# A change to a kernel

A Trainium2 kernel in Tile for eight cores. Each change is traced through the code before it is run; then its result is given, and at the end why.

## The inputs

From the reference program:

~~~python
D_MODEL = 1024
BATCH = 1
SEQ = 1024
DEPTH = 1
N_Q_HEADS = 8
N_KV_HEADS = 2
HEAD_DIM = 64
Q_GROUP = N_Q_HEADS // N_KV_HEADS
ATT_WIDTH = N_Q_HEADS * HEAD_DIM
KV_WIDTH = N_KV_HEADS * HEAD_DIM
WINDOW = 128
ATT_BLOCK = 128
SGU_WIDTH = D_MODEL // 2
SGU_GROUPS = 8
SGU_GROUP_DIM = SGU_WIDTH // SGU_GROUPS
SGU_CHUNK = 128
N_BRANCHES = 2
IN_WIDTH = ATT_WIDTH + 2 * KV_WIDTH + 2 * SGU_WIDTH + N_BRANCHES * D_MODEL
D_FF = 256 * ((8 * D_MODEL // 3 + 255) // 256)
CONV_WIDTH = 3
NORM_EPS = 1e-6
NEG_INF = -1e30
kernel_name = "hybrid_gated_swa_sgu_convffn"
_drawn_inputs = setup_float32
def setup_float32(seed: int = 0) -> dict:
    key = jax.random.key(0)
    ks = jax.random.split(key, 20)
    f32 = jnp.float32
    def nrm(k, shape, scale):
        return jax.random.normal(k, shape, f32) * scale
    return {
        "x": nrm(ks[0], (BATCH, SEQ, D_MODEL), 1.0),
        "mix_norm": 1.0 + nrm(ks[1], (DEPTH, D_MODEL), 0.05),
        "w_in": nrm(ks[2], (DEPTH, D_MODEL, IN_WIDTH), D_MODEL ** -0.5),
        "q_norm": 1.0 + nrm(ks[3], (DEPTH, HEAD_DIM), 0.05),
        "k_norm": 1.0 + nrm(ks[4], (DEPTH, HEAD_DIM), 0.05),
        "sinks": nrm(ks[5], (DEPTH, N_Q_HEADS), 0.5),
        "sgu_norm": 1.0 + nrm(ks[6], (DEPTH, SGU_WIDTH), 0.05),
        "w_s": nrm(ks[7], (DEPTH, SGU_GROUPS, SGU_CHUNK, SGU_CHUNK), SGU_CHUNK ** -0.5),
        "b_s": 1.0 + nrm(ks[8], (DEPTH, SGU_GROUPS, SGU_CHUNK), 0.1),
        "w_oa": nrm(ks[9], (DEPTH, ATT_WIDTH, D_MODEL), ATT_WIDTH ** -0.5),
        "w_ob": nrm(ks[10], (DEPTH, SGU_WIDTH, D_MODEL), SGU_WIDTH ** -0.5),
        "w_out": nrm(ks[11], (DEPTH, D_MODEL, D_MODEL), D_MODEL ** -0.5),
        "ffn_norm": 1.0 + nrm(ks[12], (DEPTH, D_MODEL), 0.05),
        "w_up": nrm(ks[13], (DEPTH, D_MODEL, 2 * D_FF), D_MODEL ** -0.5),
        "conv_w": nrm(ks[14], (DEPTH, CONV_WIDTH, 2 * D_FF), CONV_WIDTH ** -0.5),
        "conv_b": nrm(ks[15], (DEPTH, 2 * D_FF), 0.02),
        "w_down": nrm(ks[16], (DEPTH, D_FF, D_MODEL), D_FF ** -0.5),
    }
def setup_float32(seed=0):
    import zlib
    import numpy as np
    out = dict(_drawn_inputs(seed))
    spreads = {}
    factors = {'q_norm': 7.881, 'k_norm': 8.0, 'sinks': 200.0, 'sgu_norm': 4.398, 'conv_b': 4.12}
    for name, (base, spread) in spreads.items():
        noise = np.random.default_rng([zlib.crc32(name.encode()), seed]).standard_normal(out[name].shape)
        drawn = base * np.exp(spread * noise) if base else spread * noise
        out[name] = __import__('jax').numpy.asarray(drawn.astype(out[name].dtype))
    for name, factor in factors.items():
        out[name] = (out[name] * factor).astype(out[name].dtype)
    return out
def setup_inputs():
    return {k: jnp.asarray(v).astype(jnp.bfloat16) for k, v in setup_float32(0).items()}
~~~

## The kernel

This version passes the check below. Lines that stand in the diff are not repeated here, as marked.

~~~python
import numpy as np
import ml_dtypes
from concourse import bass, mybir
from concourse.kernels.custom_comms.operand import get_peer_info
from concourse.libnrt import ArmIdentity
G = [list(range(8))]
ARMS = [ArmIdentity(k, n=128) for k in range(128)]
PA = {a.logical: a.pa for a in ARMS}
BF = mybir.dt.bfloat16
F32 = mybir.dt.float32
A = mybir.AluOpType
# ... lines 12 to 17 stand in the diff
    return ap.broadcast_to(shape)
def input_shard_spec():
    return {}
def _consts():
    bf = ml_dtypes.bfloat16
    i = np.arange(128)
    ident = np.eye(128)
    m_own = (i[:, None] <= i[None, :]).astype(np.float32)
    m_prev = 1.0 - m_own
    slopes = 2.0 ** -(np.arange(8) + 1.0)
    qc = np.stack([-slopes[None, :] * i[:, None], np.broadcast_to(slopes, (128, 8))], -1)
    kc = np.stack([np.ones((128, 2)), np.broadcast_to(i[:, None], (128, 2))], -1)
    big = np.concatenate([ident, m_own, m_prev, qc.reshape(128, 16), kc.reshape(128, 4)], 1)
    prev = np.zeros((8, 128, 2, 2))
    prev[..., 0] = 1.0
    prev[:, :, :, 1] = (i - 128.0)[None, :, None]
    prev[0, :, :, 1] = -1e30
    mask = (i[None, :] <= i[:, None]).astype(np.int32)
    ind = np.zeros((8, 4, 128))
    for g in range(8):
        ind[g, g // 2, (g % 2) * 64:(g % 2) * 64 + 64] = 1.0
    return big.astype(bf), prev.reshape(1024, 4).astype(bf), mask, ind.reshape(8, 512).astype(bf)
def kernel(tc, ins, outs):
    nc = tc.nc
    out = outs[0]
    big_h, prev_h, mask_h, ind_h = _consts()
    big_d = nc.inline_tensor(big_h, name="c_big")
    prev_d = nc.inline_tensor(prev_h, name="c_prev")
    mask_d = nc.inline_tensor(mask_h, name="c_mask")
    ind_d = nc.inline_tensor(ind_h, name="c_ind")
    x = ins["x"][0]
    w_in = ins["w_in"][0].rearrange("(a p) f -> p a f", p=128)
    w_oa = ins["w_oa"][0].rearrange("(a p) f -> p a f", p=128)
    w_ob = ins["w_ob"][0].rearrange("(a p) f -> p a f", p=128)
    w_o = ins["w_out"][0].rearrange("(a p) f -> p a f", p=128)
    w_up = ins["w_up"][0].rearrange("(a p) f -> p a f", p=128)
    w_dn = ins["w_down"][0].rearrange("(a p) f -> p a f", p=128)
# ... lines 55 to 68 stand in the diff
        m_own = big[:, 128:256]
        m_prev = big[:, 256:384]
        prm0 = sb.tile([16, 128], BF, name="prm0")
# ... lines 72 to 79 stand in the diff
        nc.scalar.dma_start(out=gqk[:, 0:1], in_=ins["q_norm"][0].rearrange("(d o) -> d o", o=1))
        nc.scalar.dma_start(out=gqk[:, 1:2], in_=ins["k_norm"][0].rearrange("(d o) -> d o", o=1))
        mask = sb.tile([128, 128], mybir.dt.int32, name="mask")
        nc.scalar.dma_start(out=mask[:], in_=mask_d[:, :])
        snk = sb.tile([128, 8], BF, name="snk")
        nc.scalar.dma_start(out=snk[:], in_=bc(ins["sinks"][:, :], 0, 128))
        sgg = sb.tile([128, 512], BF, name="sgg")
        nc.scalar.dma_start(out=sgg[:], in_=bc(ins["sgu_norm"][:, :], 0, 128))
        ind = sb.tile([8, 4, 128], BF, name="ind")
# ... lines 89 to 105 stand in the diff
                                  in_=cw[t, v][bass.ds(half, 1)].rearrange("o (i f) -> (o i) f", f=128))
# ... lines 107 to 187 stand in the diff
            nc.scalar.activation(ksq[:], kv4[:, :, 0:2, :], AF.Square)
# ... lines 189 to 206 stand in the diff
            nc.vector.tensor_reduce(qss[:], qsq[:], AX.X, A.add)
            qrs = sb.tile([128, 8], F32, name="qrs")
# ... lines 209 to 242 stand in the diff
                    nc.tensor.matmul(so[:, hh * 128:(hh + 1) * 128], qT[:, h, :], kT[:, g, 1, :], start=True, stop=True)
                sp3 = sp[:].rearrange("p (h t) -> p h t", h=4)
                nc.vector.copy_predicated(sp3, bc(mask[:].unsqueeze(1), 1, 4), so[:].rearrange("p (h t) -> p h t", h=4))
                mx = sb.tile([128, 4], F32, name=f"mx{g}")
                nc.vector.tensor_reduce(mx[:], sp3, AX.X, A.max)
                nc.vector.tensor_tensor(mx[:], mx[:], snf[:, hs], A.max)
                nc.vector.tensor_scalar(negm[:, hs], mx[:], -1.0, None, A.mult)
                nc.vector.tensor_tensor(es[:, hs], snf[:, hs], mx[:], A.subtract)
                for hh in range(4):
# ... lines 252 to 365 stand in the diff
                for t in range(4):
                    nc.tensor.matmul(tp[:, t * 128:(t + 1) * 128], x2b[:, (n * 4 + t) * 128:(n * 4 + t + 1) * 128], dg[:], start=True, stop=True)
                tp3 = tp[:].rearrange("p (a t) -> p a t", a=4)
                nc.vector.tensor_tensor(hsend[:, n * 4:n * 4 + 4, :], tp3[:, :, 126:128],
# ... lines 370 to 376 stand in the diff
                    send(arm, L + 1, hal[:], hsend[:].rearrange("p a t -> p (a t)"), s_hal)
# ... lines 378 to 400 stand in the diff
                                         scale=pv[:, c + 4 * NFF:c + 4 * NFF + 1])
# ... lines 402 to 416 stand in the diff
                    nc.tensor.matmul(ob[ci][:], gT[:, 0, k, :], wd[0, k][:, a:b], start=k == 0, stop=False)
            for ci, (a, b) in enumerate(CH):
                o = ob[ci][:]
                for k in range(NFF):
# ... lines 421 to 427 stand in the diff
                    if r == 0:
                        cc.wait_inc(s_o[ci], sum(inc(L + j, L) for j in range(8)), acquire=[evs[ci][:]])
                        nc.sync.dma_start(out=out[0].rearrange("(r p) f -> p r f", r=8)[:, :, a:b], in_=evs[ci][:])
~~~

## The check

Each version is built for the chip and then run in the instruction-level simulator with its race detector on. The run must end, and the outputs must be finite and agree with the reference within bounds. A version can fail by a data race, a semaphore race, a deadlock, NaN or inf, wrong values, a read of memory that it has not written, or a refusal by the build. The simulator fills memory that was never written with NaN and refuses most reads of bytes that still belong to an earlier tile. Tile gives a tile its slot at its first write; tiles of one tag take their slots in the order in which the code first writes them, while other ready work may be reordered; a deadlock over slots is found when the kernel is built.

## Change 1, to the kernel above

~~~diff
--- before.py
+++ after.py
@@ -12,6 +12,9 @@
 AF = mybir.ActivationFunctionType
 AX = mybir.AxisListType
 NFF = 11
+LIM = 6
+CH = [(0, 512), (512, 768), (768, 1024)]
+GCH = [(0, 4), (4, 8), (8, 11)]
 def bc(ap, dim, n):
     shape = list(ap.shape)
     shape[dim] = n
@@ -55,14 +58,26 @@
     pid = nc.sync.partition_id()
     prv = (pid + 7) % 8
     half = pid % 2
-    with tc.sbuf_pool(name="sb", bufs=1) as sb, tc.sbuf_pool(name="wp", bufs=15) as wp, \
+    other = (half + 1) % 2
+    ptn = (pid + 9 - 2 * half) % 8
+    E = mybir.EngineType
+    SYNC = mybir.DependencyInfo(mybir.DependencyClass.Sync, mybir.DependencyReason.SCHED_ONLY)
+    with tc.sbuf_pool(name="sb", bufs=1) as sb, tc.sbuf_pool(name="wp", bufs=17) as wp, \
             tc.psum_pool(name="ps", bufs=8) as ps:
         def bank(dt=F32, n=512):
             return ps.tile([128, n], dt, name="bank", tag="bank")
+        loads = []
+        def ld(out, in_):
+            i = nc.sync.dma_start(out=out, in_=in_)
+            if len(loads) >= LIM:
+                tc.add_manual_dep(i.ins, loads[-LIM].ins.name, SYNC, reason="bounded queue")
+            loads.append(i)
         xo = sb.tile([128, 1024], BF, name="xo")
         xp = sb.tile([128, 1024], BF, name="xp")
-        nc.sync.dma_start(out=xo[:], in_=x[bass.ds(pid * 128, 128), :])
-        nc.sync.dma_start(out=xp[:], in_=x[bass.ds(prv * 128, 128), :])
+        xq = sb.tile([128, 1024], BF, name="xq")
+        ld(xo[:], x[bass.ds(pid * 128, 128), :])
+        ld(xp[:], x[bass.ds(prv * 128, 128), :])
+        kpc = sb.tile([128, 4], BF, name="kpc")
         big = sb.tile([128, 404], BF, name="big")
         nc.scalar.dma_start(out=big[:], in_=big_d[:, :])
         ident = big[:, 0:128]
@@ -72,8 +87,6 @@
         prm = sb.tile([88, 128], BF, name="prm")
         nc.scalar.dma_start(out=prm0[0:8, :], in_=ins["mix_norm"][0].rearrange("(a f) -> a f", f=128))
         nc.scalar.dma_start(out=prm0[8:16, :], in_=ins["ffn_norm"][0].rearrange("(a f) -> a f", f=128))
-        kpc = sb.tile([128, 4], BF, name="kpc")
-        nc.sync.dma_start(out=kpc[:], in_=prev_d[bass.ds(pid * 128, 128), :])
         cw = ins["conv_w"][0].rearrange("t (v h f) -> t v h f", v=2, h=2)
         cb = ins["conv_b"][0].rearrange("(v h f) -> v h f", v=2, h=2)
         gqk = sb.tile([64, 2], BF, name="gqk")
@@ -89,17 +102,42 @@
         nc.scalar.dma_start(out=ind[:], in_=ind_d[:, :].rearrange("g (t c) -> g t c", t=4))
         bsp = sb.tile([8, 128], BF, name="bsp")
         nc.scalar.dma_start(out=bsp[:], in_=ins["b_s"][0])
+        def wtile(shape):
+            return wp.tile(shape, BF, name="wchunk", tag="wchunk")
+        def ld_cols(src, off, dyn=None):
+            t = wtile([128, 8, 256])
+            sl = bass.ds(dyn + off, 256) if dyn is not None else slice(off, off + 256)
+            for k in range(2):
+                ld(t[:, k * 4:(k + 1) * 4, :], src[:, k * 4:(k + 1) * 4, sl])
+            return t
         win = {}
-        def load_win(c):
-            t = wp.tile([128, 8, 256], BF, name="wchunk", tag="wchunk")
-            nc.sync.dma_start(out=t[:], in_=w_in[:, :, c * 256:(c + 1) * 256])
-            win[c] = t
-        for c in (2, 0, 1):
-            load_win(c)
+        win["kv"] = ld_cols(w_in, 512)
+        win["q0"] = ld_cols(w_in, 0)
+        win["q1"] = ld_cols(w_in, 256)
+        ld(xq[:], x[bass.ds(ptn * 128, 128), :])
+        nc.sync.dma_start(out=kpc[:], in_=prev_d[bass.ds(pid * 128, 128), :])
         wsr = sb.tile([128, 8, 128], BF, name="wsr")
-        nc.sync.dma_start(out=wsr[:], in_=ins["w_s"][0].rearrange("g i j -> i g j"))
-        for c in (5, 6, 3, 4, 7, 8, 9, 10, 11, 12, 13, 14):
-            load_win(c)
+        win["sv0"] = ld_cols(w_in, 1280)
+        win["sv1"] = ld_cols(w_in, 1536)
+        ld(wsr[:], ins["w_s"][0].rearrange("g i j -> i g j"))
+        win["su0"] = ld_cols(w_in, 768)
+        win["su1"] = ld_cols(w_in, 1024)
+        for s, b0 in enumerate((1792, 2816)):
+            for c in range(2):
+                win["g", s, c] = ld_cols(w_in, b0 + c * 256, half * 512)
+        wab = []
+        for src in (w_oa, w_ob):
+            t = wtile([128, 4, 512])
+            for k in range(2):
+                ld(t[:, k * 2:k * 2 + 2, :], src[:, k * 2:k * 2 + 2, bass.ds(half * 512, 512)])
+            wab.append(t)
+        wo = {}
+        for hf, hs in enumerate((half, other)):
+            for n in range(2):
+                t = wtile([128, 4, 512])
+                for k in range(2):
+                    ld(t[:, k * 2:k * 2 + 2, :], w_o[:, bass.ds(hs * 4 + k * 2, 2), n * 512:(n + 1) * 512])
+                wo[hf, n] = t
         for t in range(3):
             for v in range(2):
                 nc.sync.dma_start(out=prm[(t * 2 + v) * NFF:(t * 2 + v + 1) * NFF, :],
@@ -107,81 +145,94 @@
         for v in range(2):
             nc.sync.dma_start(out=prm[(6 + v) * NFF:(7 + v) * NFF, :],
                               in_=cb[v][bass.ds(half, 1)].rearrange("o (i f) -> (o i) f", f=128))
-        woa, wob = [], []
-        for n in range(2):
-            for lst, src in ((woa, w_oa), (wob, w_ob)):
-                t = wp.tile([128, 4, 512], BF, name="wchunk", tag="wchunk")
-                nc.sync.dma_start(out=t[:], in_=src[:, :, n * 512:(n + 1) * 512])
-                lst.append(t)
-        wo = [[], []]
-        for n in range(2):
-            for k in range(2):
-                t = wp.tile([128, 4, 512], BF, name="wchunk", tag="wchunk")
-                nc.sync.dma_start(out=t[:], in_=w_o[:, k * 4:(k + 1) * 4, n * 512:(n + 1) * 512])
-                wo[n].append(t)
-        wup = [[sb.tile([128, 8, 128 * nt], BF, name=f"wup{v}_{j}") for j, nt in enumerate((2, 3, 3, 3))] for v in range(2)]
         wup_of = {}
         base = 0
         for j, nt in enumerate((2, 3, 3, 3)):
             for v in range(2):
+                t = sb.tile([128, 8, 128 * nt], BF, name=f"wup{v}_{j}")
                 off = v * 2816 + base * 128
-                nc.sync.dma_start(out=wup[v][j][:], in_=w_up[:, :, bass.ds(half * 1408 + off, 128 * nt)])
+                for k in range(2):
+                    ld(t[:, k * 4:k * 4 + 4, :], w_up[:, k * 4:k * 4 + 4, bass.ds(half * 1408 + off, 128 * nt)])
                 for i in range(nt):
-                    wup_of[v, base + i] = wup[v][j][:, :, i * 128:(i + 1) * 128]
+                    wup_of[v, base + i] = t[:, :, i * 128:(i + 1) * 128]
             base += nt
+        wd = {}
+        for hf, hs in enumerate((half, other)):
+            for j in range(6):
+                k0, k1 = j * 2, min(j * 2 + 2, NFF)
+                t = wtile([128, 2, 1024])
+                for k in range(k0, k1):
+                    ld(t[:, k - k0:k - k0 + 1, :], w_dn[:, bass.ds(hs * NFF + k, 1), :])
+                    wd[hf, k] = t[:, k - k0, :]
+        y2 = sb.tile([128, 2, 8, 128], BF, name="y2")
+        mT = sb.tile([128, 2, 4, 128], BF, name="mT")
+        mq = sb.tile([128, 4, 128], BF, name="mq")
         h2 = sb.tile([128, 2, 8, 130], BF, name="h2")
         hal = sb.tile([128, 16], BF, name="hal")
         gO = sb.tile([128, NFF, 128], BF, name="gO")
-        CH = [(0, 512), (512, 768), (768, 1024)]
         evs = [sb.tile([128, 8, b - a], BF, name=f"ev{i}") for i, (a, b) in enumerate(CH)]
         nc.gpsimd.memset(hal[:], 0.0)
-        GCH = [(0, 4), (4, 8), (8, 11)]
-        with tc.collective(replica_groups=G, shared_outs=[h2[:, 1], hal[:], gO[:]] + [e[:] for e in evs],
-                           sems=2 + len(GCH) + len(CH)) as cc:
-            s_hal, s_h2 = cc.sems[0:2]
-            s_g = cc.sems[2:2 + len(GCH)]
-            s_o = cc.sems[2 + len(GCH):]
+        nhalf = sb.tile([128, 8], F32, name="nhalf")
+        nc.gpsimd.memset(nhalf[:], -0.5)
+        def rstd(dst, src, eps):
+            n = 1
+            for d in list(dst.shape)[1:]:
+                n *= d
+            nc.gpsimd.tensor_scalar(dst, src, eps, None, A.add)
+            e = nhalf[:, 0:n] if len(dst.shape) == 2 else nhalf[:, 0:n].rearrange("p (a b) -> p a b", a=dst.shape[1])
+            nc.gpsimd.tensor_tensor(dst, dst, e, A.pow)
+        with tc.collective(replica_groups=G, shared_outs=[y2[:, 1], mq[:], h2[:, 1], hal[:], gO[:]] + [e[:] for e in evs],
+                           sems=5 + len(GCH) + len(CH)) as cc, \
+                tc.manual_schedule(engines={E.PE, E.Activation, E.DVE, E.Pool, E.SP}):
+            s_ys, s_ya, s_m, s_hal, s_h2 = cc.sems[0:5]
+            s_g = cc.sems[5:5 + len(GCH)]
+            s_o = cc.sems[5 + len(GCH):]
             def send(arm, to, dst, src, sem):
                 info = get_peer_info(arm.pa, PA[to])
                 cc.remote_dma(dst, src, remote_sem=sem, pid=info.peer_pid,
                               routing_id=info.peer_routing_id, dma_engine_mask=info.peer_dma_mask)
             def inc(src, dst):
                 return bin(get_peer_info(PA[src], PA[dst]).peer_dma_mask).count("1")
+            def pair_send(dst, src, sem):
+                for arm in tc.SwitchCoreId(n=128, engines=[E.Pool]):
+                    send(arm, arm.logical ^ 1, dst, src, sem)
+                cc.wait_inc(sem, 16, acquire=[dst])
+            hc = sb.tile([128, 2, 8, 128], BF, name="hc")
+            hp = sb.tile([128, 8, 128], BF, name="hp")
+            pv = sb.tile([128, 104], F32, name="pv")
+            xns = {}
+            def stats(xt, nm):
+                sq = sb.tile([128, 1024], BF, name="scr", tag="scr", bufs=2)
+                ss = sb.tile([128, 2], F32, name=f"ss{nm}")
+                nc.scalar.activation(sq[:, 0:512], xt[:, 0:512], AF.Square, accum_out=ss[:, 0:1])
+                nc.vector.scalar_tensor_tensor(sq[:, 512:1024], xt[:, 512:1024], 1.0, xt[:, 512:1024], A.mult, A.mult, accum_out=ss[:, 1:2])
+                r = sb.tile([128, 1], F32, name=f"r{nm}")
+                nc.gpsimd.tensor_tensor(r[:], ss[:, 0:1], ss[:, 1:2], A.add)
+                rstd(r[:], r[:], 1024e-6)
+                xn = sb.tile([128, 1024], BF, name=f"xn{nm}")
+                nc.vector.tensor_scalar(xn[:], xt[:], r[:], 32.0, A.mult, A.mult)
+                xns[nm] = xn
+            def transp(nm, dst):
+                xn = xns[nm]
+                for hh in range(2):
+                    pt = bank(BF, 512)
+                    for a in range(4):
+                        c = hh * 4 + a
+                        nc.tensor.transpose(pt[:, a * 128:(a + 1) * 128], xn[:, c * 128:(c + 1) * 128], ident)
+                    nc.vector.tensor_tensor(dst[:, hh * 4:hh * 4 + 4, :], pt[:].rearrange("p (a t) -> p a t", a=4),
+                                            bc(pv[:, hh * 4:hh * 4 + 4].unsqueeze(2), 2, 128), A.mult)
             pT = bank(BF, 128)
-            pv = sb.tile([128, 128], F32, name="pv")
             nc.tensor.transpose(pT[:, 0:16], prm0[:], ident[0:16, 0:16])
             nc.vector.tensor_copy(pv[:, 0:16], pT[:, 0:16])
-            nhalf = sb.tile([128, 8], F32, name="nhalf")
-            nc.gpsimd.memset(nhalf[:], -0.5)
-            def rstd(dst, src, eps):
-                n = 1
-                for d in list(dst.shape)[1:]:
-                    n *= d
-                nc.gpsimd.tensor_scalar(dst, src, eps, None, A.add)
-                e = nhalf[:, 0:n] if len(dst.shape) == 2 else nhalf[:, 0:n].rearrange("p (a b) -> p a b", a=dst.shape[1])
-                nc.gpsimd.tensor_tensor(dst, dst, e, A.pow)
-            hT = {}
-            def norm_T(xt, nm, eng):
-                sq = sb.tile([128, 1024], BF, name="scr", tag="scr", bufs=2)
-                ss = sb.tile([128, 1], F32, name=f"ss{nm}")
-                nc.scalar.activation(sq[:], xt[:], AF.Square, accum_out=ss[:])
-                r = sb.tile([128, 1], F32, name=f"r{nm}")
-                rstd(r[:], ss[:], 1024e-6)
-                xn = sb.tile([128, 1024], BF, name=f"xn{nm}")
-                nc.vector.tensor_scalar(xn[:], xt[:], r[:], 32.0, A.mult, A.mult)
-                h = sb.tile([128, 8, 128], BF, name=f"hT{nm}")
-                pt = bank(BF, 1024)
-                for a in range(8):
-                    nc.tensor.transpose(pt[:, a * 128:(a + 1) * 128], xn[:, a * 128:(a + 1) * 128], ident)
-                nc.vector.tensor_tensor(h[:], pt[:].rearrange("p (a t) -> p a t", a=8),
-                                        bc(pv[:, 0:8].unsqueeze(2), 2, 128), A.mult)
-                hT[nm] = h
-            norm_T(xo, "o", 0)
-            norm_T(xp, "p", 1)
+            stats(xo, "o")
+            transp("o", hc[:, 0])
+            stats(xp, "p")
+            transp("p", hp)
+            ho = hc[:, 0]
             kvt = bank()
-            for j, nm in enumerate(("p", "o")):
+            for j, h in ((1, ho), (0, hp)):
                 for k in range(8):
-                    nc.tensor.matmul(kvt[:, j * 256:(j + 1) * 256], hT[nm][:, k, :], win[2][:, k, :], start=k == 0, stop=k == 7)
+                    nc.tensor.matmul(kvt[:, j * 256:(j + 1) * 256], h[:, k, :], win["kv"][:, k, :], start=k == 0, stop=k == 7)
             kv4 = kvt[:].rearrange("p (j c d) -> p j c d", j=2, c=4)
             ksq = sb.tile([128, 2, 2, 64], F32, name="scr", tag="scr", bufs=2)
             kss = sb.tile([128, 2, 2], F32, name="kss")
@@ -189,18 +240,18 @@
             nc.vector.tensor_reduce(kss[:], ksq[:], AX.X, A.add)
             krs = sb.tile([128, 2, 2], F32, name="krs")
             rstd(krs[:], kss[:], 64e-6)
+            vb = sb.tile([128, 2, 128], BF, name="vb")
+            nc.scalar.copy(vb[:], kvt[:].rearrange("p (j c) -> p j c", j=2)[:, :, 128:256])
+            qt = bank()
+            for c in range(2):
+                for k in range(8):
+                    nc.tensor.matmul(qt[:, c * 256:(c + 1) * 256], ho[:, k, :], win[f"q{c}"][:, k, :], start=k == 0, stop=k == 7)
             ka = sb.tile([128, 2, 2, 66], BF, name="ka")
             nc.vector.tensor_copy(ka[:, 0, :, 64:66], kpc[:].rearrange("p (c e) -> p c e", c=2))
             nc.vector.tensor_copy(ka[:, 1, :, 64:66], big[:, 400:404].rearrange("p (c e) -> p c e", c=2))
             for j in range(2):
                 nc.vector.tensor_tensor(ka[:, j, :, 0:64], kv4[:, j, 0:2, :], bc(krs[:, j].unsqueeze(2), 2, 64), A.mult)
-            vb = sb.tile([128, 2, 128], BF, name="vb")
-            nc.scalar.copy(vb[:], kvt[:].rearrange("p (j c) -> p j c", j=2)[:, :, 128:256])
-            qt = bank()
-            for k in range(8):
-                for c in range(2):
-                    nc.tensor.matmul(qt[:, c * 256:(c + 1) * 256], hT["o"][:, k, :], win[c][:, k, :], start=(k == 0 and c == 0), stop=k == 7,
-                                     skip_group_check=True)
+            stats(xq, "q")
             qsq = sb.tile([128, 8, 64], F32, name="scr", tag="scr", bufs=2)
             qss = sb.tile([128, 8], F32, name="qss")
             nc.scalar.activation(qsq[:], qt[:].rearrange("p (h d) -> p h d", h=8), AF.Square)
@@ -209,34 +260,46 @@
             rstd(qrs[:], qss[:], 64e-6)
             qa = sb.tile([128, 8, 66], BF, name="qa")
             nc.vector.tensor_copy(qa[:, :, 64:66], big[:, 384:400].rearrange("p (h e) -> p h e", h=8))
-            nc.vector.tensor_tensor(qa[:, :, 0:64], qt[:].rearrange("p (h d) -> p h d", h=8),
-                                    bc(qrs[:].unsqueeze(2), 2, 64), A.mult)
             qsc = sb.tile([66, 1], F32, name="qsc")
             nc.vector.memset(qsc[:], 1.0)
             nc.vector.scalar_tensor_tensor(qsc[0:64, :], gqk[:, 0:1], 8.0, gqk[:, 1:2], A.mult, A.mult)
+            snf = sb.tile([128, 8], F32, name="snf")
+            nc.vector.tensor_copy(snf[:], snk[:])
+            transp("q", hc[:, 1])
+            nc.vector.tensor_tensor(qa[:, :, 0:64], qt[:].rearrange("p (h d) -> p h d", h=8),
+                                    bc(qrs[:].unsqueeze(2), 2, 64), A.mult)
+            svp = bank()
+            for c in range(2):
+                for k in range(8):
+                    nc.tensor.matmul(svp[:, c * 256:(c + 1) * 256], ho[:, k, :], win[f"sv{c}"][:, k, :], start=k == 0, stop=k == 7)
             kTp = bank(BF, 512)
             for j in range(2):
                 for c in range(2):
                     nc.tensor.transpose(kTp[0:66, (c * 2 + j) * 128:(c * 2 + j + 1) * 128], ka[:, j, c, :], ident)
             kT = sb.tile([66, 2, 2, 128], BF, name="kT")
-            nc.vector.tensor_copy(kT[:].rearrange("p c j t -> p (c j t)"), kTp[0:66, :])
-            qTp = bank(BF, 1024)
-            for h in range(8):
-                nc.tensor.transpose(qTp[0:66, h * 128:(h + 1) * 128], qa[:, h, :], ident)
+            nc.scalar.copy(kT[:].rearrange("p c j t -> p (c j t)"), kTp[0:66, :])
             qT = sb.tile([66, 8, 128], BF, name="qT")
-            nc.vector.tensor_scalar(qT[:].rearrange("p h t -> p (h t)"), qTp[0:66, :], qsc[:], None, A.mult)
-            snf = sb.tile([128, 8], F32, name="snf")
-            nc.vector.tensor_copy(snf[:], snk[:])
+            for g in range(2):
+                qTp = bank(BF, 512)
+                for hh in range(4):
+                    nc.tensor.transpose(qTp[0:66, hh * 128:(hh + 1) * 128], qa[:, g * 4 + hh, :], ident)
+                nc.scalar.activation(qT[:, g * 4:g * 4 + 4, :].rearrange("p h t -> p (h t)"), qTp[0:66, :], AF.Identity, scale=qsc[:])
+            wT = sb.tile([128, 8, 128], BF, name="wT")
+            wTp = bank(BF, 1024)
+            for g in range(8):
+                nc.tensor.transpose(wTp[:, g * 128:(g + 1) * 128], wsr[:, g, :], ident)
+            nc.vector.tensor_tensor(wT[:], wTp[:].rearrange("p (g i) -> p g i", g=8), bc(m_own.unsqueeze(1), 1, 8), A.mult)
             negm = sb.tile([128, 8], F32, name="negm")
             den = sb.tile([128, 8], F32, name="den")
             es = sb.tile([128, 8], F32, name="es")
             rec = sb.tile([128, 8], F32, name="rec")
             P = sb.tile([128, 8, 128], BF, name="P")
-            Pn = P
+            sps = []
             for g in range(2):
                 hs = slice(g * 4, g * 4 + 4)
                 sp = bank()
                 so = bank()
+                sps.append(sp)
                 for hh in range(4):
                     h = g * 4 + hh
                     nc.tensor.matmul(sp[:, hh * 128:(hh + 1) * 128], qT[:, h, :], kT[:, g, 0, :], start=True, stop=True)
@@ -252,114 +315,103 @@
                     h = g * 4 + hh
                     nc.scalar.activation(P[:, h, :], sp[:, hh * 128:(hh + 1) * 128], AF.Exp, bias=negm[:, h:h + 1], accum_out=den[:, h:h + 1])
                 nc.scalar.activation(es[:, hs], es[:, hs], AF.Exp)
-                nc.vector.tensor_tensor(den[:, hs], den[:, hs], es[:, hs], A.add)
-                nc.vector.reciprocal(rec[:, hs], den[:, hs])
-                nc.vector.tensor_tensor(Pn[:, hs], P[:, hs], bc(rec[:, hs].unsqueeze(2), 2, 128), A.mult)
+            sup = bank()
+            for t in range(4):
+                for k in range(8):
+                    nc.tensor.matmul(sup[:, t * 128:(t + 1) * 128], win[f"su{t // 2}"][:, k, (t % 2) * 128:(t % 2 + 1) * 128], ho[:, k, :],
+                                     start=k == 0, stop=k == 7)
+            gv = sb.tile([128, 512], F32, name="gv")
+            nc.scalar.activation(gv[:], svp[:], AF.Gelu_apprx_tanh)
+            gss = sb.tile([128, 1], F32, name="gss")
+            gsq = sb.tile([128, 512], F32, name="scr", tag="scr", bufs=2)
+            nc.scalar.activation(gsq[:], gv[:], AF.Square, accum_out=gss[:])
+            uT = sb.tile([128, 512], BF, name="uT")
+            nc.scalar.activation(uT[:], sup[:], AF.Gelu_apprx_tanh)
+            grs = sb.tile([128, 1], F32, name="grs")
+            rstd(grs[:], gss[:], 512e-6)
+            nc.vector.tensor_tensor(den[:], den[:], es[:], A.add)
+            nc.vector.reciprocal(rec[:], den[:])
+            nc.vector.tensor_tensor(P[:], P[:], bc(rec[:].unsqueeze(2), 2, 128), A.mult)
+            nc.vector.tensor_scalar(grs[:], grs[:], 512.0 ** 0.5, None, A.mult)
+            vn = sb.tile([128, 512], BF, name="vn")
+            nc.vector.scalar_tensor_tensor(vn[:], gv[:], grs[:], sgg[:], A.mult, A.mult)
+            tg = [sb.tile([128, 4, 256], F32, name=f"tg{s}") for s in range(2)]
+            def gates(s, c):
+                gp = bank()
+                for t in range(2):
+                    for k in range(8):
+                        nc.tensor.matmul(gp[:, t * 256:(t + 1) * 256], win["g", s, c][:, k, t * 128:(t + 1) * 128], hc[:, :, k, :],
+                                         start=k == 0, stop=k == 7)
+                nc.scalar.activation(tg[s][:, c * 2:c * 2 + 2, :].rearrange("p c t -> p (c t)"), gp[:], AF.Tanh, scale=0.5)
+            gates(0, 0)
             PTp = bank(BF, 1024)
             PTo = sb.tile([128, 8, 128], BF, name="PTo")
             PTv = sb.tile([128, 8, 128], BF, name="PTv")
             for h in range(8):
-                nc.tensor.transpose(PTp[:, h * 128:(h + 1) * 128], Pn[:, h, :], ident)
+                nc.tensor.transpose(PTp[:, h * 128:(h + 1) * 128], P[:, h, :], ident)
             PT3 = PTp[:].rearrange("p (h t) -> p h t", h=8)
             nc.vector.tensor_tensor(PTo[:], PT3, bc(m_own.unsqueeze(1), 1, 8), A.mult)
             nc.vector.tensor_tensor(PTv[:], PT3, bc(m_prev.unsqueeze(1), 1, 8), A.mult)
+            mp = bank()
+            for t in range(4):
+                nc.tensor.matmul(mp[:, t * 128:(t + 1) * 128], ind[:, t, :], bsp[:], start=t == 0, stop=False, skip_group_check=True)
+            for t in range(4):
+                for par in range(2):
+                    g = t * 2 + par
+                    nc.tensor.matmul(mp[par * 64:(par + 1) * 64, t * 128:(t + 1) * 128], vn[:, g * 64:(g + 1) * 64], wT[:, g, :],
+                                     start=False, stop=True, skip_group_check=True)
+            nc.vector.tensor_tensor(y2[:, 0, 4:8, :].rearrange("p t i -> p (t i)"), mp[:], uT[:], A.mult)
+            pair_send(y2[:, 1, 4:8, :], y2[:, 0, 4:8, :], s_ys)
+            gates(0, 1)
             yp = bank()
-            yA = sb.tile([128, 4, 128], BF, name="yA")
             for g in range(2):
                 for par in range(2):
                     o = yp[par * 64:(par + 1) * 64, g * 256:(g + 1) * 256]
                     for j, pt in enumerate((PTv, PTo)):
                         nc.tensor.matmul(o, vb[:, j, g * 64:(g + 1) * 64], pt[:, g * 4 + par:g * 4 + 4:2, :],
                                          start=j == 0, stop=j == 1, skip_group_check=True)
-            nc.scalar.copy(yA[:].rearrange("p c t -> p (c t)"), yp[:])
-            wTp = bank(BF, 1024)
-            wT = sb.tile([128, 8, 128], BF, name="wT")
-            for g in range(8):
-                nc.tensor.transpose(wTp[:, g * 128:(g + 1) * 128], wsr[:, g, :], ident)
-            nc.vector.tensor_tensor(wT[:], wTp[:].rearrange("p (g i) -> p g i", g=8), bc(m_own.unsqueeze(1), 1, 8), A.mult)
-            svp = bank()
-            for k in range(8):
-                for c in range(2):
-                    nc.tensor.matmul(svp[:, c * 256:(c + 1) * 256], hT["o"][:, k, :], win[5 + c][:, k, :], start=(k == 0 and c == 0), stop=k == 7,
-                                     skip_group_check=True)
-            gv = sb.tile([128, 512], F32, name="gv")
-            nc.scalar.activation(gv[:], svp[:], AF.Gelu_apprx_tanh)
-            gsq = sb.tile([128, 512], F32, name="scr", tag="scr", bufs=2)
-            gss = sb.tile([128, 1], F32, name="gss")
-            nc.scalar.activation(gsq[:], gv[:], AF.Square, accum_out=gss[:])
-            grs = sb.tile([128, 1], F32, name="grs")
-            rstd(grs[:], gss[:], 512e-6)
-            nc.vector.tensor_scalar(grs[:], grs[:], 512.0 ** 0.5, None, A.mult)
-            vn = sb.tile([128, 512], BF, name="vn")
-            nc.vector.scalar_tensor_tensor(vn[:], gv[:], grs[:], sgg[:], A.mult, A.mult)
-            sup = bank()
-            for t in range(4):
-                for k in range(8):
-                    nc.tensor.matmul(sup[:, t * 128:(t + 1) * 128], win[3 + t // 2][:, k, (t % 2) * 128:(t % 2 + 1) * 128], hT["o"][:, k, :],
-                                     start=k == 0, stop=k == 7)
-            uT = sb.tile([128, 512], BF, name="uT")
-            nc.scalar.activation(uT[:], sup[:], AF.Gelu_apprx_tanh)
-            mp = bank()
-            for t in range(4):
-                o = mp[:, t * 128:(t + 1) * 128]
-                nc.tensor.matmul(o, ind[:, t, :], bsp[:], start=t == 0, stop=False, skip_group_check=True)
-            for t in range(4):
-                for par in range(2):
-                    g = t * 2 + par
-                    nc.tensor.matmul(mp[par * 64:(par + 1) * 64, t * 128:(t + 1) * 128], vn[:, g * 64:(g + 1) * 64], wT[:, g, :],
-                                     start=False, stop=True, skip_group_check=True)
-            yS = sb.tile([128, 4, 128], BF, name="yS")
-            nc.vector.tensor_tensor(yS[:].rearrange("p t i -> p (t i)"), mp[:], uT[:], A.mult)
-            tg = [sb.tile([128, 2, 512], F32, name=f"tg{s}") for s in range(2)]
-            for s in range(2):
-                for n in range(2):
-                    gp = bank()
-                    for t in range(4):
-                        ct = n * 4 + t
-                        w = win[7 + s * 4 + ct // 2]
-                        for k in range(8):
-                            nc.tensor.matmul(gp[:, t * 128:(t + 1) * 128], w[:, k, (ct % 2) * 128:(ct % 2 + 1) * 128], hT["o"][:, k, :],
-                                             start=k == 0, stop=k == 7)
-                    nc.scalar.activation(tg[s][:, n, :], gp[:], AF.Tanh, scale=0.5)
-            wd = {}
-            for hf in range(2):
-                for j in range(6):
-                    k0, k1 = j * 2, min(j * 2 + 2, NFF)
-                    t = wp.tile([128, 2, 1024], BF, name="wchunk", tag="wchunk")
-                    hsel = half if hf == 0 else (half + 1) % 2
-                    nc.sync.dma_start(out=t[:, 0:k1 - k0, :], in_=w_dn[:, bass.ds(hsel * NFF + k0, k1 - k0), :])
-                    for k in range(k0, k1):
-                        wd[hf, k] = t[:, k - k0, :]
-            mT = sb.tile([128, 8, 128], BF, name="mT")
-            for n in range(2):
-                part = []
-                for s, (y, w) in enumerate(((yA, woa), (yS, wob))):
+            nc.vector.tensor_copy(y2[:, 0, 0:4, :].rearrange("p c t -> p (c t)"), yp[:])
+            pair_send(y2[:, 1, 0:4, :], y2[:, 0, 0:4, :], s_ya)
+            gates(1, 0)
+            gates(1, 1)
+            for c in range(2):
+                part = {}
+                for s in (1, 0):
                     mm = bank()
-                    for t in range(4):
+                    for t in range(2):
                         for k in range(4):
-                            nc.tensor.matmul(mm[:, t * 128:(t + 1) * 128], w[n][:, k, t * 128:(t + 1) * 128], y[:, k, :],
-                                             start=k == 0, stop=k == 3)
-                    z = sb.tile([128, 512], F32, name="mz", tag="mz", bufs=2)
-                    nc.vector.scalar_tensor_tensor(z[:], tg[s][:, n, :], 1.0, mm[:], A.add, A.mult)
-                    part.append(z)
-                nc.vector.tensor_tensor(mT[:, n * 4:(n + 1) * 4, :].rearrange("p t i -> p (t i)"), part[0][:], part[1][:], A.add)
+                            nc.tensor.matmul(mm[:, t * 256:(t + 1) * 256], wab[s][:, k, (c * 2 + t) * 128:(c * 2 + t + 1) * 128],
+                                             y2[:, :, (0, 4)[s] + k, :], start=k == 0, stop=k == 3)
+                    z = sb.tile([128, 512], F32, name="mz", tag="mz", bufs=3)
+                    nc.vector.scalar_tensor_tensor(z[:], tg[s][:, c * 2:c * 2 + 2, :].rearrange("p c t -> p (c t)"), 1.0, mm[:], A.add, A.mult)
+                    part[s] = z
+                nc.vector.tensor_tensor(mT[:, :, c * 2:c * 2 + 2, :].rearrange("p s c t -> p c s t"),
+                                        part[0][:].rearrange("p (c s t) -> p c s t", c=2, s=2),
+                                        part[1][:].rearrange("p (c s t) -> p c s t", c=2, s=2), A.add)
+            pair_send(mq[:], mT[:, 1], s_m)
             x2 = sb.tile([128, 1024], F32, name="x2")
             x2b = sb.tile([128, 1024], BF, name="x2b")
             s2 = sb.tile([128, 2], F32, name="s2")
             sq2 = sb.tile([128, 1024], BF, name="scr", tag="scr", bufs=2)
+            om = [bank(), bank()]
             for n in range(2):
-                om = bank()
+                for k in range(4):
+                    nc.tensor.matmul(om[n][:], mT[:, 0, k, :], wo[0, n][:, k, :], start=k == 0, stop=False)
+            for n in range(2):
                 sl = slice(n * 512, (n + 1) * 512)
-                for k in range(8):
-                    nc.tensor.matmul(om[:], mT[:, k, :], wo[n][k // 4][:, k % 4, :], start=k == 0, stop=k == 7)
-                nc.vector.scalar_tensor_tensor(x2[:, sl], om[:], 0.5, xo[:, sl], A.mult, A.add)
+                for k in range(4):
+                    nc.tensor.matmul(om[n][:], mq[:, k, :], wo[1, n][:, k, :], start=False, stop=k == 3)
+                nc.vector.scalar_tensor_tensor(x2[:, sl], om[n][:], 0.5, xo[:, sl], A.mult, A.add)
                 nc.scalar.activation(sq2[:, sl], x2[:, sl], AF.Square, accum_out=s2[:, n:n + 1])
                 nc.vector.tensor_copy(x2b[:, sl], x2[:, sl])
             r2 = sb.tile([128, 1], F32, name="r2")
-            nc.vector.tensor_tensor(r2[:], s2[:, 0:1], s2[:, 1:2], A.add)
+            nc.gpsimd.tensor_tensor(r2[:], s2[:, 0:1], s2[:, 1:2], A.add)
             rstd(r2[:], r2[:], 1024e-6)
             dg = sb.tile([128, 128], BF, name="dg")
             nc.vector.tensor_scalar(dg[:], ident, r2[:], 32.0, A.mult, A.mult)
+            cT = bank(BF, 128)
+            nc.tensor.transpose(cT[:, 0:88], prm[:], ident[0:88, 0:88])
+            nc.scalar.copy(pv[:, 16:104], cT[:, 0:88])
             hsend = sb.tile([128, 8, 2], BF, name="hsend")
             for n in range(2):
                 tp = bank()
@@ -370,7 +422,7 @@
                                         bc(pv[:, 8 + n * 4:12 + n * 4].unsqueeze(2), 2, 2), A.mult)
                 nc.vector.tensor_tensor(h2[:, 0, n * 4:n * 4 + 4, 2:130], tp3,
                                         bc(pv[:, 8 + n * 4:12 + n * 4].unsqueeze(2), 2, 128), A.mult)
-            for arm in tc.SwitchCoreId(n=128, engines=[mybir.EngineType.Pool]):
+            for arm in tc.SwitchCoreId(n=128, engines=[E.Pool]):
                 L = arm.logical
                 r = L % 8
                 if r < 7:
@@ -378,23 +430,20 @@
                 if r > 0:
                     cc.wait_inc(s_hal, inc(L - 1, L), acquire=[hal[:]])
             nc.vector.tensor_copy(h2[:, 0, :, 0:2], hal[:].rearrange("p (a t) -> p a t", a=8))
-            for arm in tc.SwitchCoreId(n=128, engines=[mybir.EngineType.Pool]):
-                L = arm.logical
-                send(arm, L ^ 1, h2[:, 1], h2[:, 0], s_h2)
-            cc.wait_inc(s_h2, 16, acquire=[h2[:, 1]])
+            pair_send(h2[:, 1], h2[:, 0], s_h2)
             gT = sb.tile([128, 2, NFF, 128], BF, name="gT")
             pend = list(GCH)
-            cT = bank(BF, 128)
-            nc.tensor.transpose(cT[:, 0:88], prm[:], ident[0:88, 0:88])
-            nc.vector.tensor_copy(pv[:, 16:104], cT[:, 0:88])
-            for i in range(NFF):
+            zs = {}
+            def up(i):
+                for v in range(2):
+                    zb = bank()
+                    for k in range(8):
+                        nc.tensor.matmul(zb[:, 0:260], wup_of[v, i][:, k, :], h2[:, :, k, :], start=k == 0, stop=k == 7)
+                    zs[v, i] = zb
+            def conv(i):
                 cv = []
                 for v in range(2):
-                    zb = bank()
-                    z = zb[:, 0:260].rearrange("p (s t) -> p s t", s=2)
-                    w = wup_of[v, i]
-                    for k in range(8):
-                        nc.tensor.matmul(zb[:, 0:260], w[:, k, :], h2[:, :, k, :], start=k == 0, stop=k == 7)
+                    z = zs[v, i][:, 0:260].rearrange("p (s t) -> p s t", s=2)
                     c = 16 + v * NFF + i
                     t0 = sb.tile([128, 2, 128], F32, name=f"t0{v}", tag=f"t0{v}", bufs=3)
                     nc.scalar.activation(t0[:], z[:, :, 2:130], AF.Identity, bias=pv[:, c + 6 * NFF:c + 6 * NFF + 1],
@@ -402,15 +451,22 @@
                     nc.vector.scalar_tensor_tensor(t0[:], z[:, :, 1:129], pv[:, c + 2 * NFF:c + 2 * NFF + 1], t0[:], A.mult, A.add)
                     nc.vector.scalar_tensor_tensor(t0[:], z[:, :, 0:128], pv[:, c:c + 1], t0[:], A.mult, A.add)
                     cv.append(t0)
-                sg = sb.tile([128, 2, 128], F32, name="sg", tag="sg", bufs=3)
+                return cv
+            def glu(i, cv):
+                sg = sb.tile([128, 2, 128], F32, name="sg", tag="sg", bufs=2)
                 nc.scalar.activation(sg[:], cv[0][:], AF.Silu)
                 nc.vector.tensor_tensor(gT[:, :, i, :], sg[:], cv[1][:], A.mult)
                 if pend and pend[0][1] == i + 1:
                     a, b = pend.pop(0)
-                    sem = s_g[len(GCH) - len(pend) - 1]
-                    for arm in tc.SwitchCoreId(n=128, engines=[mybir.EngineType.Pool]):
-                        send(arm, arm.logical ^ 1, gO[:, a:b, :], gT[:, 1, a:b, :], sem)
-                    cc.wait_inc(sem, 16, acquire=[gO[:, a:b, :]])
+                    pair_send(gO[:, a:b, :], gT[:, 1, a:b, :], s_g[len(GCH) - len(pend) - 1])
+            prev = None
+            for i in range(NFF):
+                up(i)
+                cv = conv(i)
+                if prev is not None:
+                    glu(i - 1, prev)
+                prev = cv
+            glu(NFF - 1, prev)
             ob = [bank(F32, b - a) for a, b in CH]
             for k in range(NFF):
                 for ci, (a, b) in enumerate(CH):
@@ -421,7 +477,7 @@
                     nc.tensor.matmul(o, gO[:, k, :], wd[1, k][:, a:b], start=False, stop=k == NFF - 1)
                 yt = sb.tile([128, b - a], BF, name=f"yt{ci}")
                 nc.vector.tensor_tensor(yt[:], o, x2[:, a:b], A.add)
-                for arm in tc.SwitchCoreId(n=128, engines=[mybir.EngineType.Pool, mybir.EngineType.SP]):
+                for arm in tc.SwitchCoreId(n=128, engines=[E.Pool, E.SP]):
                     L = arm.logical
                     r = L % 8
                     send(arm, L - r, evs[ci][:, r, :], yt[:], s_o[ci])
~~~

### Trace

1. Hunks in order.
- Constants: `LIM`, `CH`, `GCH` move to module level.
- Setup: adds `other`, `ptn`, `SYNC`. `wp` goes from 15 to 17 slots. `ld` adds a dependency six loads back. `xq` is new and `kpc` moves.
- Loads: `win` is keyed by name, gate columns are taken by `half`, and `wab`, `wo` and `wd` are loaded early and split.
- Collective: `y2` and `mq` become shared, sems become 5+3+3=11, and `manual_schedule` covers five engines. `pair_send`, `stats` and `transp` are added.
- Attention and SGU are reordered. `hc` holds own and partner tokens.
- Gates and the mixer compute half the channels for two cores' tokens.
- Output projection: two open groups `om[0]`, `om[1]`. `cT` moves earlier.
- FFN loop: `up`/`conv`/`glu` run one step apart, and `sg` goes from 3 to 2 bufs.

2. `wchunk` slots. The tiles are kv, q0, q1, sv0, sv1, su0, su1 (7), gates (11), `wab` (13), `wo` (17), then `wd` 12 more, 29 in all. Do the `wd` tiles wait on something behind them? The first takes a slot when kv's matmuls finish. The twelfth needs twelve earlier tiles released, which at the latest means a `wab` tile, read by `mm`. `mm` needs `y2`, sent by Pool, and no SP load after `wd`. `wd` is first read by `ob`, the last matmuls. `tc.add_manual_dep(i.ins, loads[-LIM].ins.name, ...)` points only to older loads. No cycle follows. Each slot is 4096 bytes for `[128,8,256]`, `[128,4,512]` and `[128,2,1024]` alike. In the last `wd` tile only `k=10` is written, and `wd[hf, 10]` reads only that half.

3. Indices. For pid 0, `ptn = 9 % 8 = 1`; pid 1 gives 8 % 8 = 0; pid 6 gives 15 % 8 = 7; pid 7 gives 14 % 8 = 6. This is the same partner as `arm.logical ^ 1` within the group. Gate columns are 1792 + c·256 + half·512 for branch 0, ending at 2816, and 2816 upward for branch 1, ending at 3840 = IN_WIDTH. SGU values at 1280 and 1536 and inputs at 768 and 1024 match the old chunks 5, 6, 3, 4.

4. Mixer values. `mm` contracts `wab[s][:, k, ...]` with `y2[:, :, (0, 4)[s] + k, :]`. Attention sits at 0:4 and SGU at 4:8, and both are written that way. Output columns are (t, token set, token), as in `tg`. `mT[:, 0]` is own tokens for the own channel half, and `mT[:, 1]` goes to the partner's `mq`. `wo[0]` takes rows `half*4..` with `mT[:, 0]`, and `wo[1]` takes `other` with `mq`. The sum covers all eight row blocks once.

5. PSUM bits. `qt` and `svp` now finish c=0 before c=1 starts with `start=k == 0`. The second start clears bits, not data, and the first group is already closed. The same holds for `kvt`, `gp` and `mm`. `om[0]` and `om[1]` stay open together but are separate banks. The Trainium skill's PSUM page ties the clearing to one 2 KiB bank, so they do not disturb each other.

6. Bank supply in manual order. Could `so` for g=1 starve? The live banks then are `svp` (its reader `gv` comes after both Exp groups), possibly `sp` and `so` of g=0, and `sp` of g=1. `kTp`, both `qTp`, `wTp`, `kvt` and `qt` are released by copies that precede on ACT or DVE. Strict rotation would put `so` g=1 on `svp`'s slot and block, but slots come from a free pool, so a free one exists. Later, `sup`, gate bank, `PTp`, `mp` and `yp` each have a reader ahead of the next need. The FFN has at most four `zb` banks in flight, and `ob` takes three.

7. Engine order. DVE's `xn` waits for Pool's `rstd`, which waits for ACT's Square and DVE's own earlier half. PE's `transp("q")` follows `qt` and needs `xnq`, which depends on nothing later on PE. `kTp` needs `ka`, written before it in DVE order. Pool's order is `krs`, q's `r`, `qrs`, `grs`, `s_ys`, `s_ya`, `s_m`, `r2`, halo. Every core sends before it waits, so partners cannot block each other.

8. Semaphores. Each `pair_send` has its own semaphore and one `wait_inc(sem, 16)`, the count already used for the same peers by `s_h2`. The three `s_g` chunks are distinct. `y2[:, 1]` and `mq` have no local writer, and their reads follow `acquire=[dst]`.

9. Names and bounds. `pv` is 104 wide; the last index is 16 + 11 + 10 + 66 = 103. Columns 16:104 are written by `nc.scalar.copy` before `conv`. `sq` in `stats` is written in halves by ACT and DVE, on disjoint columns. The `scr` tag's two slots turn over: `ksq` is released by its reduce, before `qsq` is needed.

10. Operands. Pool touches only `ss`, `r`, `s2`, all SBUF. `qT` through ACT uses `scale=qsc[:]` with 66 partitions against 66. The new `mT` add has three free dims; an operand of such a `tensor_tensor` has three such pairs beyond the partition. How `scalar_tensor_tensor`'s `accum_out` folds is not shown; a sum is what the code expects. The output is bf16 but the accumulator is fp32.

11. Space in bytes, 32-byte rounding.
- `wp` 69632.
- Inputs and constants through `wsr` 12448; `wup` 45056.
- `y2`, `mT`, `mq`, `h2`, `hal`, `gO`, `evs`, `nhalf`: 30592.
- `hc`, `hp`, `pv`, `scr`, stats, `xn`: 16992.
- `kss` to `snf` 2304; `kT`, `qT`, `wT`, softmax, `P` 7296.
- `gv` to `vn` 4160; `tg` 8192; `PTo`/`PTv` 4096; `mz` 6144.
- `x2` to `hsend` 6496; `gT` 5632; `t0` 6144; `sg` 2048; `yt` 2048.

The total is 229280. The active 224 KiB is 229376, leaving 96 bytes. The Trainium skill's SBUF page takes 16 KiB off for the software descriptor ring, which would leave 212992 and refuse this. Which limit this build uses is not in the printed lines. The local loads go through SP and ACT, and none is a plain Pool DMA. The cuts to `sg` and `pv` bring the sum just under 224 KiB, which fits a build that hands out the whole active size. The place stays open, the main risk.

12. Weighing. Dataflow, banks, semaphores and slot order close. Space is the one serious doubt: a refusal if the ring is reserved. Next is the accumulator fold. The riskiest new access is the read of `y2[:, 1]` by `mm`, closed by `cc.wait_inc(sem, 16, acquire=[dst])`. The forecast is a pass, with a build refusal for space as the alternative.

Verdict before the run: it passes the check (chance of passing: 62 in 100).

### Result

The version was refused by the build.

~~~text
ValueError: Not enough space for pool "wp" with 68 kb per partition, max_allocated=0 in MemoryType.SB. There was 51.875 kb per partition left
Pool allocated at kernel.py:77
~~~

## Trying a fix

Step 11 named this fault. The message's 68 kb is the 17 slots of `wp`; 51.875 kb is left, 16.125 too little. Dropping four slots frees only 16, so a repair needs `bufs=12`: 48 kb, and still one slot for each of the twelve `wd` tiles.

~~~diff
--- before.py
+++ after.py
@@ -63,5 +63,5 @@
     E = mybir.EngineType
     SYNC = mybir.DependencyInfo(mybir.DependencyClass.Sync, mybir.DependencyReason.SCHED_ONLY)
-    with tc.sbuf_pool(name="sb", bufs=1) as sb, tc.sbuf_pool(name="wp", bufs=17) as wp, \
+    with tc.sbuf_pool(name="sb", bufs=1) as sb, tc.sbuf_pool(name="wp", bufs=12) as wp, \
             tc.psum_pool(name="ps", bufs=8) as ps:
         def bank(dt=F32, n=512):
~~~

`wp` takes 48 kb of the 51.875, leaving 3.875. Tile n now waits until n-12 earlier tiles are released: `wab[1]` and the `wo` tiles need kv through sv1 released, whose matmuls need no later load; the `wd` tiles need su0 through `wo[1, 1]`, all read before `ob`. So no slot cycle follows. Faults that the refusal hid remain possible: the manual order around the early loads, the bank supply, and the fold of `accum_out`. Chance of passing: 69 in 100.

The patched version passed the check.

The run confirms that a 48 kb `wp` fits and builds; the patched version was not run on a chip. The patch cures the overflow. It gives up the wider pool: `wab[1]` and the four `wo` tiles, which had free slots at 17, now wait for kv through sv1, and each `wd` tile needs five more earlier tiles released, the last all those through `wo[1, 1]`. Twelve slots are also fewer than the 15 before the change. "a repair needs `bufs=12`" is false: `bufs=13` lacks only 128 bytes, and `mz` with `bufs=2` would free 2048.

## Why change 1 failed

What decides the case is the usable size. The Trainium skill's SBUF page gives about 208 KiB per partition on trn2: 224 active less 16 for the DMA-descriptor scratch. The printed `sb` tiles sum to 159712 bytes, and subtracting them from 212992 comes within 160 bytes of what the build had left, so the scratch was reserved. Before the change `bufs=15`, 60 KiB, stood beside a smaller `sb`.

On a chip. The build refuses this version, so no program exists and nothing reaches a chip.

The trace in hindsight. Step 11 went wrong at its finish. It formed the sum nearly right, quoted the page's 16 KiB reserve, then set it aside: "none is a plain Pool DMA" and "fits a build that hands out the whole active size". Lack of plain Pool DMAs among the local loads was assumed to release the reserve, with no line or page saying so. The page lists the reserve without condition, so the forecast should have been a refusal.

The sum also missed `mx{g}`, two tiles of 32 bytes: the total is 229344, leaving 32 bytes under 224 KiB, not 96. If the unexplained 160 bytes also count, `wp` would have been 128 bytes short even at 224 KiB.

Step 1 says that `LIM` moves to module level, but the diff only adds it: it is new. Step 7 treats the receives as waits on Pool, and its list omits the `r` of "o" and "p". By default `cc.wait_inc` only declares the count; later users of the `acquire=` buffers wait. Its conclusion, that partners do not block each other, could not be tried in this version, but the patched version keeps the same sends and passed. Step 6's "at most four `zb` banks" is unsupported: no printed line holds PE to that, only the eight slots do. Step 10's list of what Pool touches is too short, since `rstd` also runs there on `krs`, `qrs`, `grs` and `nhalf`; all of these are in SBUF, so its point holds. No second fault was named; the accumulator fold was a doubt only, and the patched version, which keeps it, passed.

To carry over. When a change adds tiles to an SBUF pool and slots to another, sum both in bytes against about 208 KiB on trn2, not 224. Do not waive the descriptor scratch because no plain Pool DMA is in sight.
